# Reordering of the start-up phase: the first value-weight chunk's high/low split, the modulation accumulation, the PSUM evacuation order, the value-projection matmul order and filler matmuls

A Trainium2 kernel in raw Bass, reviewed for correctness before it was run.

## The reference

~~~python
import jax
import jax.numpy as jnp
from jax import lax
import numpy as np
D_MODEL = 1024
BATCH = 1
SEQ = 512
DEPTH = 1
CHUNK = 128
SGU_HEADS = 8
SGU_HEAD_DIM = D_MODEL // SGU_HEADS
SGU_WIDTH = SGU_HEADS * SGU_HEAD_DIM
POOL_WINDOWS = (2, 4, 8, 16)
POOL_GROUPS = len(POOL_WINDOWS)
POOL_WIDTH = D_MODEL
POOL_GROUP_DIM = POOL_WIDTH // POOL_GROUPS
N_BRANCHES = 2
SPLIT_SGU = 2 * SGU_WIDTH
SPLIT_POOL = SPLIT_SGU + POOL_WIDTH
IN_WIDTH = SPLIT_POOL + N_BRANCHES * D_MODEL
N_EXPERTS = 16
N_EXPERT_GROUPS = 4
EXPERTS_PER_GROUP = N_EXPERTS // N_EXPERT_GROUPS
TOP_K = 2
D_EXPERT = D_MODEL // 2
N_MOD = 6
EPS = 1e-6
kernel_name = 'hybrid_sgu_pool_grouped_moe_adaln'
def rmsnorm(x, g):
    xf = x.astype(jnp.float32)
    y = xf * lax.rsqrt(jnp.mean(xf * xf, axis=-1, keepdims=True) + EPS)
    return (y * g.astype(jnp.float32)).astype(x.dtype)
def layernorm(x, g):
    xf = x.astype(jnp.float32)
    xc = xf - jnp.mean(xf, axis=-1, keepdims=True)
    y = xc * lax.rsqrt(jnp.mean(xc * xc, axis=-1, keepdims=True) + EPS)
    return (y * g.astype(jnp.float32)).astype(x.dtype)
def modulate(h, shift, scale):
    return h * (1 + scale[:, None, :]) + shift[:, None, :]
def spatial_gating(z, v_g, w_s, b_s):
    u, v = jnp.split(z, 2, axis=-1)
    v = layernorm(v, v_g)
    B, S, _ = v.shape
    n_chunks = S // CHUNK
    v = v.reshape(B, n_chunks, CHUNK, SGU_HEADS, SGU_HEAD_DIM)
    causal = jnp.tril(jnp.ones((CHUNK, CHUNK), dtype=bool))
    w = jnp.where(causal[None], w_s, jnp.zeros((), w_s.dtype))
    s = jnp.einsum('hij,bnjhc->bnihc', w, v)
    s = s + jnp.swapaxes(b_s, 0, 1)[None, None, :, :, None]
    return u * s.reshape(B, S, SGU_WIDTH)
def multiscale_pool(p, w_pool, pool_scale):
    B, S, _ = p.shape
    pf = p.astype(jnp.float32)
    cs0 = jnp.pad(jnp.cumsum(pf, axis=1), ((0, 0), (1, 0), (0, 0)))
    pos = jnp.arange(1, S + 1)
    outs = []
    for gi, w in enumerate(POOL_WINDOWS):
        lo, hi = gi * POOL_GROUP_DIM, (gi + 1) * POOL_GROUP_DIM
        c_g = cs0[:, :, lo:hi]
        lagged = jnp.pad(c_g[:, :S - w + 1], ((0, 0), (w - 1, 0), (0, 0)))
        count = jnp.minimum(pos, w).astype(jnp.float32)[None, :, None]
        outs.append((c_g[:, 1:] - lagged) / count - pf[:, :, lo:hi])
    pooled = jnp.stack(outs, axis=2).astype(p.dtype)
    mixed = jnp.einsum('bsgc,gcd->bsgd', pooled, w_pool)
    return mixed.reshape(B, S, POOL_WIDTH) * pool_scale
def grouped_moe(h, router_w, router_bias, w_gate, w_up, w_down):
    B, S, D = h.shape
    t = h.reshape(-1, D)
    logits = jnp.dot(t.astype(jnp.float32), router_w.astype(jnp.float32))
    probs = jax.nn.softmax(logits, axis=-1)
    sel = (probs + router_bias.astype(jnp.float32)).reshape(-1, N_EXPERT_GROUPS, EXPERTS_PER_GROUP)
    group_score = jnp.sum(lax.top_k(sel, TOP_K)[0], axis=-1)
    g_idx = jnp.argmax(group_score, axis=-1)
    in_group = jnp.take_along_axis(sel, g_idx[:, None, None], axis=1)[:, 0]
    _, loc = lax.top_k(in_group, TOP_K)
    e_idx = g_idx[:, None] * EXPERTS_PER_GROUP + loc
    wts = jnp.take_along_axis(probs, e_idx, axis=1)
    wts = wts / jnp.sum(wts, axis=-1, keepdims=True)
    combine = jnp.einsum('tk,tke->te', wts,
                         jax.nn.one_hot(e_idx, N_EXPERTS, dtype=jnp.float32)).astype(h.dtype)
    g = jnp.einsum('td,edf->tef', t, w_gate)
    u = jnp.einsum('td,edf->tef', t, w_up)
    a = jax.nn.silu(g) * u * combine[:, :, None]
    y = jnp.einsum('tef,efd->td', a, w_down)
    return y.reshape(B, S, D)
def setup_inputs(seed: int = 0) -> dict:
    key = jax.random.key(seed)
    ks = jax.random.split(key, 24)
    f32 = jnp.float32
    nrm = lambda k, shape, s: jax.random.normal(k, shape, f32) * s
    L, D = DEPTH, D_MODEL
    return {
        'x': nrm(ks[0], (BATCH, SEQ, D), 1.0),
        'c': nrm(ks[1], (BATCH, D), 1.0),
        'w_ada': nrm(ks[2], (L, D, N_MOD * D), 0.5 * D ** -0.5),
        'b_ada': nrm(ks[3], (L, N_MOD * D), 0.02),
        'norm_mix_g': 1.0 + nrm(ks[4], (L, D), 0.02),
        'w_in': nrm(ks[5], (L, D, IN_WIDTH), D ** -0.5),
        'v_norm_g': 1.0 + nrm(ks[6], (L, SGU_WIDTH), 0.02),
        'sgu_w': nrm(ks[7], (L, SGU_HEADS, CHUNK, CHUNK), CHUNK ** -0.5),
        'sgu_b': 1.0 + nrm(ks[8], (L, SGU_HEADS, CHUNK), 0.1),
        'pool_w': nrm(ks[9], (L, POOL_GROUPS, POOL_GROUP_DIM, POOL_GROUP_DIM), POOL_GROUP_DIM ** -0.5),
        'pool_scale': 1.0 + nrm(ks[10], (L, POOL_WIDTH), 0.1),
        'w_branch_a': nrm(ks[11], (L, SGU_WIDTH, D), SGU_WIDTH ** -0.5),
        'w_branch_b': nrm(ks[12], (L, POOL_WIDTH, D), POOL_WIDTH ** -0.5),
        'w_out': nrm(ks[13], (L, D, D), D ** -0.5),
        'norm_ffn_g': 1.0 + nrm(ks[14], (L, D), 0.02),
        'router_w': nrm(ks[15], (D, N_EXPERTS), D ** -0.5),
        'router_bias': nrm(ks[16], (N_EXPERTS,), 0.01),
        'w_exp_gate': nrm(ks[17], (L, N_EXPERTS, D, D_EXPERT), D ** -0.5),
        'w_exp_up': nrm(ks[18], (L, N_EXPERTS, D, D_EXPERT), D ** -0.5),
        'w_exp_down': nrm(ks[19], (L, N_EXPERTS, D_EXPERT, D), D_EXPERT ** -0.5),
        'final_norm_g': 1.0 + nrm(ks[20], (D,), 0.02),
    }
def reference(x, c, w_ada, b_ada, norm_mix_g, w_in, v_norm_g, sgu_w, sgu_b, pool_w, pool_scale,
              w_branch_a, w_branch_b, w_out, norm_ffn_g, router_w, router_bias,
              w_exp_gate, w_exp_up, w_exp_down, final_norm_g):
    c_act = jax.nn.silu(c)
    for l in range(DEPTH):
        mod = jnp.dot(c_act, w_ada[l]) + b_ada[l]
        sh_m, sc_m, g_m, sh_f, sc_f, g_f = jnp.split(mod, N_MOD, axis=-1)
        h = modulate(rmsnorm(x, norm_mix_g[l]), sh_m, sc_m)
        z = jnp.einsum('bsd,de->bse', h, w_in[l])
        z_sgu, z_pool, z_gate = jnp.split(z, [SPLIT_SGU, SPLIT_POOL], axis=-1)
        y_a = spatial_gating(jax.nn.gelu(z_sgu), v_norm_g[l], sgu_w[l], sgu_b[l])
        y_b = multiscale_pool(z_pool, pool_w[l], pool_scale[l])
        gates = jax.nn.sigmoid(z_gate.astype(jnp.float32)).astype(x.dtype)
        gate_a, gate_b = jnp.split(gates, N_BRANCHES, axis=-1)
        merged = (gate_a * jnp.einsum('bsc,cd->bsd', y_a, w_branch_a[l])
                  + gate_b * jnp.einsum('bsc,cd->bsd', y_b, w_branch_b[l]))
        x = x + g_m[:, None, :] * jnp.einsum('bsd,de->bse', merged, w_out[l])
        hf = modulate(rmsnorm(x, norm_ffn_g[l]), sh_f, sc_f)
        x = x + g_f[:, None, :] * grouped_moe(hf, router_w, router_bias,
                                              w_exp_gate[l], w_exp_up[l], w_exp_down[l])
    return rmsnorm(x, final_norm_g)
_drawn_inputs = setup_inputs
def setup_inputs(seed=0):
    import zlib
    import numpy as np
    out = dict(_drawn_inputs(seed))
    spreads = {}
    factors = {'norm_mix_g': 6.159,
     'v_norm_g': 17.753,
     'final_norm_g': 8.116,
     'norm_ffn_g': 8.0,
     'router_bias': 4.248}
    for name, (base, spread) in spreads.items():
        noise = np.random.default_rng([zlib.crc32(name.encode()), seed]).standard_normal(out[name].shape)
        drawn = base * np.exp(spread * noise) if base else spread * noise
        out[name] = jnp.asarray(drawn.astype(out[name].dtype))
    for name, factor in factors.items():
        out[name] = (out[name] * factor).astype(out[name].dtype)
    return out
~~~

## The kernel before

This version passed the check below.

Parts that the change does not touch are left out, as marked.

~~~python
from contextlib import ExitStack
import concourse.bass as bass
from concourse import mybir
F32 = mybir.dt.float32
F32R = mybir.dt.float32r
I32 = mybir.dt.int32
ALU = mybir.AluOpType
ACT = mybir.ActivationFunctionType
AX_X = mybir.AxisListType.X
ds = bass.ds
P = 128
SEQ = 512
NT = SEQ // P
D = 1024
ND = D // P
NH = 8
E = 16
EG = 4
FE = D // 2
NF = FE // P
WINDOWS = (2, 4, 8, 16)
EPS = 1e-6
CH = 2048
CC = CH // ND
RING_A = 4
RING = 6
V0, U0, P0, G0, O0 = 0, 4, 8, 12, 28
M0 = 32
RAW_ADA = 8
RAW_V = 0
RAW_G = RAW_V + G0
ADA_PLACE = (0, 1, 3, 4, 6, 7, 9, 10)
V_PLACE = (2, 5, 8, 11)
V_SPLIT = (2, 3, 0, 1)
V_GROUPS = ((0, 0), (1, 0), (2, 0), (3, 0), (0, 1), (1, 1), (2, 1))
V_FIRST = V_GROUPS[2:] + V_GROUPS[:2]
MOD_BANK = 7
RAW_O = RAW_G + 32
TILES_MAX = E + 8
LAST_BANK = 2
LOGIT_BANK = (4, 1, 5, 6)
TURN_BANK = ((0, 1), (5, 0), (6, 2), (7, 3))
TAIL = 3
SKIP = 2048
LEAST = 1.1754943508222875e-38
FIN_X = (2, 4, 6, 8)
def tokens_moe_kernel(nc, A, out):
    w_ada = A["w_ada"][0].rearrange("(k p) n -> p k n", p=P)
    w_in = A["w_in"][0].rearrange("(k p) n -> p k n", p=P)
    w_a = A["w_branch_a"][0].rearrange("(k p) n -> p k n", p=P)
    w_b = A["w_branch_b"][0].rearrange("(k p) n -> p k n", p=P)
    w_out = A["w_out"][0].rearrange("(k p) n -> p k n", p=P)
    w_gate = A["w_exp_gate"][0].rearrange("e (k p) f -> e p k f", p=P)
    w_up = A["w_exp_up"][0].rearrange("e (k p) f -> e p k f", p=P)
# ... lines 55 to 57 left out
    hf_dram = nc.dram_tensor("hf_rows", (SEQ, D), F32, kind="Internal").ap()
    y_dram = nc.dram_tensor("expert_rows", (2 * SEQ, D), F32, kind="Internal").ap()
# ... lines 60 to 62 left out
    with ctx:
        def sb(name, shape, dt=F32):
            return ctx.enter_context(nc.sbuf_tensor(name, shape, dt))
        def sem(name):
            return ctx.enter_context(nc.semaphore(name))
        ps = ctx.enter_context(nc.psum_tensor("ps", [P, 8, 512], F32))
# ... lines 69 to 73 left out
        with nc.sbuf_tensor("below_kept", [P, 8 * CH], F32), nc.sbuf_tensor("xT_kept", [P, ND, SEQ], F32) as xT_kept:
            pass
        wsplit = sb("wsplit", [P, RING, 2, CH], F32R)
        with nc.sbuf_tensor("hT", [P, 2, ND, SEQ], F32R) as hT:
# ... lines 78 to 81 left out
        with nc.sbuf_tensor("below_tail", [P, 3 * D], F32), nc.sbuf_tensor("tail_sel", [P, TAIL, SEQ], F32R) as tail_sel:
            pass
        with nc.sbuf_tensor("below_sel", [P, 3 * D], F32), nc.sbuf_tensor("sel", [P, NT, P], F32R) as sel:
            pass
        with nc.sbuf_tensor("below_first", [P, D], F32), nc.sbuf_tensor("first_lo", [P, ND, P], F32R) as first_lo:
# ... lines 87 to 89 left out
        with nc.sbuf_tensor("first_hi", [P, ND, P], F32R) as first_hi:
# ... lines 91 to 223 left out
        def mix_lo(dve, V, i):
            for j in range(2):
                m = 2 * (3 - i) + j
                dve.wait_ge(yb_hi, 2 * i + j + 1)
                V.scalar_tensor_tensor(out=yb[:, 1, m, :], in0=ps[:, 2 * i + j, :], scalar=cols[:, 24 + m:25 + m],
                                       in1=yb[:, 0, m, :].bitcast(F32), op0=ALU.mult,
                                       op1=ALU.subtract).then_inc(yb_lo, 1)
        def turned(act, activation, t):
            for half in range(2):
# ... lines 233 to 237 left out
        block = ctx.enter_context(nc.Block())
        def split_slot(n):
            if n == M0 - 1:
                return 4
# ... lines 242 to 245 left out
            return n % 2 if n < M0 else (n - M0 + 2) % RING
        def raw_place(n):
            if n < U0:
                return V_PLACE[n] % RING_A, 16
# ... lines 250 to 257 left out
        def _(sp):
            def load(slot, src, k):
                sp.dma_start(raw[:, slot, :].rearrange("p (k n) -> p k n", k=k), src).then_inc(landed[slot], 16)
            for i, name in enumerate(("c", "norm_mix_g", "v_norm_g", "pool_scale")):
                sp.dma_start(rows_c[8 * i:8 * i + 8, :],
# ... lines 263 to 268 left out
            def load_ada(i):
                q, kh, slot = i // 2, i % 2, ADA_PLACE[i] % RING_A
                chunk = raw[:, slot, :].rearrange("p (k s n) -> p k s n", k=4, s=2)
                for part in range(2):
                    sp.dma_start(chunk[:, :, part, :],
                                 shift_scale[:, 4 * kh:4 * kh + 4, part, q * CC:(q + 1) * CC]).then_inc(ada_in[i], 16)
            def load_v(q):
                load(V_PLACE[q] % RING_A, w_in[:, 2 * q:2 * q + 2, D:2 * D], 2)
# ... lines 277 to 282 left out
            load_v(0)
            load_ada(2)
            sp.wait_ge(ada_used, 1)
            load_ada(3)
            sp.wait_ge(ada_used, 2)
            load_v(1)
            sp.wait_ge(lo_ready, 1)
            load_ada(4)
            sp.wait_ge(ada_used, 3)
            load_ada(5)
            sp.wait_ge(ada_used, 4)
            load_v(2)
            sp.wait_ge(lo_ready, 2)
            load_ada(6)
            sp.wait_ge(ada_used, 5)
            load_ada(7)
            sp.wait_ge(ada_used, 6)
            load_v(3)
            sp.wait_ge(zero_row, 1)
            for t in range(NT):
                sp.dma_start(y_pairs[t].rearrange("p (a n) -> p a n", n=D),
                             wsT.unsqueeze(1).broadcast_to([P, 2, D])).then_inc(y_zero, 16)
            sp.dma_start(wnat.rearrange("p (h j) -> p h j", h=NH),
                         A["sgu_w"][0].rearrange("h i j -> i h j")).then_inc(wnat_in, 16)
            for n in range(U0, G0):
                if n in (U0 + 1, U0 + 2):
                    sp.wait_ge(ada_used, n - U0 + 6)
                else:
                    sp.wait_ge(lo_ready, max(n - RING_A + 1, 3))
                if n < P0:
                    load(n % RING_A, w_in[:, :, (n - U0) * CC:(n - U0 + 1) * CC], ND)
                else:
                    g = 3 - (n - P0)
                    load(n % RING_A, w_in[:, :, 2 * D + g * CC:2 * D + (g + 1) * CC], ND)
            sp.wait_ge(s_mm, NH)
            sp.dma_start(raw[:, 4, :].rearrange("p (a n) -> p a n", n=256),
                         A["pool_w"][0].rearrange("g (k p) n -> p (g k) n", p=P)).then_inc(wpool_in, 16)
            with sp.Fori(0, 4) as q:
                for j, (w, c0) in enumerate(((w_in, 3 * D), (w_a, 0), (w_in, 4 * D), (w_b, 0))):
                    wait_reg(sp, lo_ready, q * 4 + (P0 + 1 + j))
                    wait_reg(sp, ada_used, q * 4 + (5 + j))
                    load(j, w[:, :, ds(q * CC + c0, CC)], ND)
                for j in range(4):
                    wait_reg(sp, lo_ready, q * 4 + (G0 + 1 + j))
                    load(j, w_ada[:, :, ds(q * (4 * CC) + (2 * D + j * CC), CC)], ND)
            for j in range(4):
                sp.wait_ge(ada_used, RAW_ADA + 12 + j + 1)
                half, kh = j % 2, j // 2
                load(j, w_out[:, 4 * kh:4 * kh + 4, half * 512:half * 512 + 512], 4)
            sp.wait_ge(m_lo, ND)
# ... lines 333 to 349 left out
            for c in range(2):
                sp.wait_ge(lo_ready, M0 + 3 + c)
                load(c + 4, w_down[0, :, 2 * c:2 * c + 2, :], 2)
            def part(i, table, chunks, source):
                new = sp.value_load(weights_of[0:1, 0, ds(table, 1)], min_val=0, max_val=1)
                again = sp.value_load(weights_of[0:1, 1, ds(table, 1)], min_val=0, max_val=1)
# ... lines 356 to 360 left out
                with sp.If(again > 0):
                    for c in chunks:
                        wait_reg(sp, lo_ready, i * 6 + (25 + c))
                        sp.dma_start(signal[:, c, :], A["router_bias"]).then_inc(landed[c], 16)
            sp.wait_ge(tiles_ready, 1)
            tiles = sp.value_load(expert_of[0:1, 31:32], min_val=0, max_val=7) + E
# ... lines 367 to 385 left out
        def _(pool):
            g = nc.gpsimd
            g.memset(wsT, 0.0).then_inc(zero_row, 1)
            g.memset(ident[:, :], 0.0)
            g.memset(ones[:, :], 1.0)
# ... lines 391 to 408 left out
            g.tensor_copy(tok_f[:, :], tok_i[:, :]).then_inc(consts, 1)
            pool.wait_ge(wnat_in, 16)
            w_ihj = wnat.rearrange("p (h j) -> p h j", h=NH)
            g.affine_select(out=w_ihj, in_=w_ihj, compare_op=ALU.is_ge, fill=0.0, base=0,
                            pattern=[[0, NH], [-1, P]], channel_multiplier=1).then_inc(causal, 1)
            for h in range(NH):
                pool.wait_ge(ya_hi, h + 1)
                g.tensor_tensor(ya[:, 1, h, :], u[:, h, :], ya[:, 0, h, :].bitcast(F32),
                                ALU.subtract).then_inc(ya_lo, 1)
            pool.wait_ge(mix_mm, NH)
            g.memset(macc_b, 0.0).then_inc(maccb_zero, 1)
            pool.wait_ge(maccb_zero, 1)
            pool.dma_start(macc_b[0:1, :], A["b_ada"][:, 2 * D:6 * D]).then_inc(bb_in, 16)
            def gather(j):
# ... lines 423 to 427 left out
                g.indirect_dma_start(out=hg, out_offset=None, in_=hf_dram,
                                     in_offset=bass.IndirectOffsetOnAxis(ap=tok_idx[:, 0:1], axis=0),
                                     bounds_check=SEQ - 1, oob_is_err=False).then_inc(gathered, 16)
            def scatter(j):
                wait_reg(pool, y_ready, j + 1)
                wait_reg(pool, dest_ready, j + 1)
                g.indirect_dma_start(out=y_dram, out_offset=bass.IndirectOffsetOnAxis(ap=dest_now[:, 0:1], axis=0),
                                     in_=y, in_offset=None, bounds_check=2 * SEQ - 1,
                                     oob_is_err=False).then_inc(scattered, 16)
            for c in range(2):
                pool.wait_ge(hi_ready, M0 + c + 1)
                pool.wait_ge(lo_ready, M0 + c)
                g.tensor_tensor(wsplit[:, c + 2, 1, :], raw[:, c + 2, :], wsplit[:, c + 2, 0, :].bitcast(F32),
                                ALU.subtract).then_inc(lo_ready, 1)
            pool.wait_ge(row_ready, 4)
            for t in range(NT - 1):
# ... lines 444 to 449 left out
            for j in range(4):
                gather(j)
            pool.wait_ge(y_zero, 16 * NT)
            scatter(0)
            pool.wait_ge(tiles_ready, 1)
# ... lines 455 to 461 left out
            for t in range(NT):
                pool.dma_start(x_tiles[:, t, :], y_pairs[t][:, 0:D], accum_op=ALU.add).then_inc(y_in[t], 16)
            for t in range(NT):
                pool.wait_ge(y_in[t], 16)
                pool.dma_start(x_tiles[:, t, :], y_pairs[t][:, D:2 * D], accum_op=ALU.add).then_inc(y_in[t], 16)
            pool.wait_ge(gfin_in, 16)
            for t in range(NT - 1):
# ... lines 469 to 471 left out
        def _(act):
            A_ = nc.scalar.activation
            def hi(n, slot, count, used=None):
                act.wait_ge(landed[slot], count)
                if used is not None:
                    act.wait_ge(chunk_used, used)
                A_(wsplit[:, n, 0, :], raw[:, slot, :], ACT.Copy).then_inc(hi_ready, 1)
            def root_table(use):
                A_(root[:, NT + use:NT + use + 1], eps_col[:, :], ACT.Sqrt)
            act.wait_ge(cols_ready, 1)
            A_(c_silu[:, :], cols[:, 0:ND], ACT.Silu).then_inc(c_ready, 1)
            act.wait_ge(consts, 1)
            root_table(0)
            def x_scaled(t):
                act.wait_ge(rms_ready, t - 1)
                A_(x_tiles[:, t, :], x_tiles[:, t, :], ACT.Copy, scale=stats[:, t:t + 1]).then_inc(xhat_late, 1)
            for t in range(NT):
                act.wait_ge(x_in[t], 16)
                if t:
                    act.wait_ge(squares, t)
                A_(raw[:, 5, 0:D], x_tiles[:, t, :], ACT.Square, accum_out=stats[:, t:t + 1]).then_inc(squares, 1)
                act.wait_ge(squares, t + 1)
                A_(root[:, t:t + 1], stats[:, t:t + 1], ACT.Sqrt, bias=eps_col[:, 0:1],
                   scale=1.0 / D).then_inc(x_rooted, 1)
            x_scaled(2)
            x_scaled(3)
            act.wait_ge(xT_t, NT)
            for b in (6, 4, 2):
                A_(xT_kept[:, b:b + 2, :], ps[:, b:b + 2, :], ACT.Copy).then_inc(xT_saved, 1)
            hi(split_slot(0), *raw_place(0))
            def x_block(k):
                return ps[:, k, :] if k < 2 else xT_kept[:, k, :]
            def h_quarter(q):
                act.wait_ge(gain_ready, q + 1)
                for k in (2 * q, 2 * q + 1):
                    if k >= 2:
                        act.wait_ge(xT_saved, 3)
                    A_(x_block(k), x_block(k), ACT.Identity, scale=gain[:, k:k + 1],
                       bias=mod_cols[:, k:k + 1]).then_inc(h_aff, 1)
                for k in (2 * q, 2 * q + 1):
                    act.wait_ge(h_aff, k + 1)
                    A_(hT[:, 0, k, :], x_block(k), ACT.Copy).then_inc(h_hi, 1)
            for q in range(4):
                h_quarter(q)
                if q < 3:
                    hi(split_slot(q + 1), *raw_place(q + 1))
            act.dma_start(router[:, :, :], A["router_w"].rearrange("(k p) e -> p k e", p=P)).then_inc(router_in, 16)
            act.dma_start(bias_row[:, :], A["router_bias"].partition_broadcast(P)).then_inc(bias_in, 16)
            hi(split_slot(U0), *raw_place(U0))
            act.wait_ge(h_lo, ND)
            hi(split_slot(U0 + 1), *raw_place(U0 + 1))
            for i, (t, half) in enumerate(V_GROUPS + ((3, 1),)):
                if i < 7:
                    act.wait_ge(v_mm, i + 1)
                else:
                    act.wait_ge(chunk_used, U0)
                b = 4 * half + t
                A_(v[:, t * D + half * 512:t * D + half * 512 + 512], ps[:, b, :],
                   ACT.Gelu_apprx_tanh, accum_out=stats[:, 8 + b:9 + b]).then_inc(v_gelu, 1)
            for n in range(U0, G0):
                if n > U0:
                    s, count = raw_place(n + 1) if n + 1 < G0 else (0, 16 * (RAW_G // RING_A + 1))
                    hi((n + 1) % 2, s, count, n if n + 1 >= P0 else U0)
# ... lines 535 to 541 left out
                if n == U0 + 1:
                    act.wait_ge(ws_t, 1)
                    act.wait_ge(y_zero, 16 * NT)
                    A_(wsT, ps[:, 6:8, :].rearrange("p b n -> p (b n)"), ACT.Copy).then_inc(ws_ready, 1)
                    act.wait_ge(ws_ready, 1)
                    act.dma_start(bsb, A["sgu_b"][0].rearrange("h i -> (h i)").partition_broadcast(P)).then_inc(bsb_in, 16)
# ... lines 548 to 561 left out
                if n >= P0:
                    i = n - P0
                    act.wait_ge(chunk_used, n + 1)
                    act.wait_ge(ya_lo, NH)
                    act.wait_ge(s_mm, NH)
                    for j in range(2):
                        if i:
# ... lines 569 to 572 left out
            with act.Fori(0, 4) as q:
                def hi_next(j):
                    act.wait_ge(landed[(j + 1) % 4], (q * 2 + (RAW_G // 4 + 1 + (2 if j == 3 else 0))) * 16)
                    act.wait_ge(chunk_used, q * 4 + (G0 + j))
                    A_(wsplit[:, (j + 1) % 2, 0, :], raw[:, (j + 1) % 4, :], ACT.Copy).then_inc(hi_ready, 1)
                hi_next(0)
                act.wait_ge(chunk_used, q * 4 + (G0 + 1))
# ... lines 580 to 588 left out
            for k in range(ND):
                act.wait_ge(merge_b, k + 1)
                A_(hT[:, 0, k, :], merged[:, k, :], ACT.Copy).then_inc(m_hi, 1)
            root_table(1)
            hi(split_slot(O0 + 1), *raw_place(O0 + 1), O0)
# ... lines 594 to 701 left out
        def _(dve):
            V = nc.vector
# ... lines 704 to 707 left out
            def done():
                dve.wait_ge(chain, steps[0])
            def lo(n, slot):
                V.tensor_tensor(wsplit[:, n, 1, :], raw[:, slot, :], wsplit[:, n, 0, :].bitcast(F32),
                                ALU.subtract).then_inc(lo_ready, 1)
            def lo_n(n, slot):
                dve.wait_ge(hi_ready, n + 1)
                lo(split_slot(n), slot)
            def inv_rms(col, n):
# ... lines 717 to 732 left out
            def root_inverse_1(t):
# ... lines 734 to 741 left out
                done()
            def ada(acc, slot, a):
                for k in range(ND):
                    ins = V.scalar_tensor_tensor(out=acc, in0=raw[:, slot, k * CC:(k + 1) * CC],
# ... lines 746 to 749 left out
                    else:
                        ins.then_inc(ada_used, 1)
            dve.wait_ge(cols_t, 1)
            V.tensor_copy(cols[:, :], ps[:, 7, 32:80]).then_inc(cols_ready, 1)
            dve.wait_ge(c_ready, 1)
            def x_inverse(t):
                m, half, z, q = stats[:, t:t + 1], nrm[:, 0:1], nrm[:, NT:NT + 1], nrm[:, 2 * NT:2 * NT + 1]
                dve.wait_ge(squares, t + 1)
                step(V.tensor_scalar(half, m, -0.5 / D, -0.5 * EPS, ALU.mult, ALU.add))
                dve.wait_ge(x_rooted, t + 1)
                step(V.reciprocal(z, root[:, t:t + 1]))
                done()
                step(V.scalar_tensor_tensor(out=q, in0=z, scalar=half, in1=z, op0=ALU.mult, op1=ALU.mult))
                done()
                ins = V.scalar_tensor_tensor(out=m, in0=q, scalar=1.5, in1=z, op0=ALU.add, op1=ALU.mult)
                if t < 2:
                    step(ins)
                    done()
                    V.tensor_scalar(x_tiles[:, t, :], x_tiles[:, t, :], m, None, ALU.mult).then_inc(xhat_ready, 1)
                else:
                    ins.then_inc(rms_ready, 1)
                    dve.wait_ge(rms_ready, t - 1)
            def ada_head(i):
                r, block = ADA_PLACE[i], i // 2
                acc = macc_a[:, block, :]
                dve.wait_ge(ada_in[i], 32)
                if i % 2:
                    dve.wait_ge(ada_used, i)
                for k in range(4):
                    w_k, c_k = raw[:, r % RING_A, k * 512:(k + 1) * 512], c_silu[:, 4 * (i % 2) + k:4 * (i % 2) + k + 1]
                    if k == 0 and i % 2 == 0:
                        ins = V.tensor_scalar(acc, w_k, c_k, None, ALU.mult)
                    else:
                        ins = V.scalar_tensor_tensor(out=acc, in0=w_k, scalar=c_k, in1=acc, op0=ALU.mult, op1=ALU.add)
                    if k < 3:
                        step(ins)
                        done()
                    else:
                        ins.then_inc(ada_used, 1)
            def modulation(q):
                c, c8 = slice(2 * q, 2 * q + 2), slice(8 + 2 * q, 10 + 2 * q)
                dve.wait_ge(mod_mm, q + 1)
                step(V.tensor_tensor(mod_cols[:, c8], ps[:, MOD_BANK, 2:4], cols[:, 40 + 2 * q:42 + 2 * q], ALU.add))
                step(V.tensor_tensor(mod_cols[:, c], ps[:, MOD_BANK, 0:2], cols[:, 32 + 2 * q:34 + 2 * q], ALU.add))
                done()
                V.scalar_tensor_tensor(out=gain[:, c], in0=mod_cols[:, c8], scalar=1.0, in1=cols[:, c8],
                                       op0=ALU.add, op1=ALU.mult).then_inc(gain_ready, 1)
            def h_low(k):
                dve.wait_ge(h_hi, k + 1)
                V.tensor_tensor(hT[:, 1, k, :], ps[:, k, :] if k < 2 else xT_kept[:, k, :],
                                hT[:, 0, k, :].bitcast(F32), ALU.subtract).then_inc(h_lo, 1)
            def first_lo_part(k):
                c, slot = slice(k * D, (k + 1) * D), raw_place(0)[0]
                V.tensor_tensor(wsplit[:, V_SPLIT[0], 1, c], raw[:, slot, c], wsplit[:, V_SPLIT[0], 0, c].bitcast(F32),
                                ALU.subtract).then_inc((lo_first, lo_ready)[k], 1)
            x_inverse(0)
            x_inverse(1)
            ada_head(0)
            x_inverse(2)
            x_inverse(3)
            ada_head(1)
            dve.wait_ge(consts, 2)
            step(V.reciprocal(inv_count[:, :], iota1[:, 0:16]))
            modulation(0)
            dve.wait_ge(hi_ready, 1)
            for k in range(2):
                first_lo_part(k)
                h_low(k)
            for q in range(1, 4):
                ada_head(2 * q)
                ada_head(2 * q + 1)
                dve.wait_ge(hi_ready, q + 1)
                low, high, slot = wsplit[:, V_SPLIT[q], 1, :], wsplit[:, V_SPLIT[q], 0, :].bitcast(F32), raw_place(q)[0]
                V.tensor_tensor(low[:, 0:D], raw[:, slot, 0:D], high[:, 0:D], ALU.subtract).then_inc(lo_first, 1)
                modulation(q)
                dve.wait_ge(lo_first, q + 1)
                V.tensor_tensor(low[:, D:2 * D], raw[:, slot, D:2 * D], high[:, D:2 * D],
                                ALU.subtract).then_inc(lo_ready, 1)
                h_low(2 * q)
                h_low(2 * q + 1)
            for n in range(V0, G0):
                if n >= U0 - 1:
                    lo_n(n + 1, (RAW_V + n + 1) % RING_A)
                if n == U0:
                    dve.wait_ge(v_gelu, 2 * NT)
                    step(V.tensor_tensor(stats[:, 16:20], stats[:, 8:12], stats[:, 12:16], ALU.add))
                    done()
                    step(V.tensor_scalar(stats[:, 16:20], stats[:, 16:20], 1.0 / D, None, ALU.mult))
                    done()
                    for t in range(NT):
                        V.tensor_scalar(v[:, t * D:(t + 1) * D], v[:, t * D:(t + 1) * D], stats[:, 16 + t:17 + t],
                                        None, ALU.subtract).then_inc(v_centred, 1)
                    dve.wait_ge(v_square, NT)
                    inv_rms(20, NT)
                    for t in range(NT):
                        V.tensor_scalar(v[:, t * D:(t + 1) * D], v[:, t * D:(t + 1) * D], stats[:, 20 + t:21 + t],
                                        None, ALU.mult).then_inc(v_ready, 1)
                if n == P0:
                    dve.wait_ge(bsb_in, 16)
                    for h in range(NH):
# ... lines 850 to 856 left out
                        V.tensor_tensor(u[:, h, :], ps[:, h, :], u[:, h, :], ALU.mult).then_inc(ya_f, 1)
                    dve.wait_ge(ya_lo, NH)
                    step(V.memset(z[0][:, 0:16], 0.0))
                    step(V.memset(z[1][:, 0:16], 0.0))
                    done()
                if n >= P0:
# ... lines 863 to 866 left out
                    for j in range(2):
# ... lines 868 to 883 left out
                        V.tensor_tensor(out_j[:, 0:w - 1], src[:, 16:16 + w - 1], z[j][:, 16:16 + w - 1],
                                        ALU.subtract).then_inc(pooled_ready, 1)
                        dve.wait_ge(pooled_ready, 2 * i + j + 1)
                if n > P0 + 1:
                    mix_lo(dve, V, n - P0 - 2)
            mix_lo(dve, V, 2)
            mix_lo(dve, V, 3)
            dve.wait_ge(mix_mm, NH)
            dve.wait_ge(bb_in, 16)
            def merged_lo(k):
                dve.wait_ge(m_hi, k + 1)
                V.tensor_tensor(hT[:, 1, k, :], merged[:, k, :], hT[:, 0, k, :].bitcast(F32),
                                ALU.subtract).then_inc(m_lo, 1)
            def gate_round(q, last=False):
                def lo_next(j):
                    dve.wait_ge(hi_ready, q * 4 + (G0 + j + 2))
                    lo((j + 1) % 2, (j + 1) % 4)
                def ada_next(j):
                    dve.wait_ge(landed[j], (q * 2 + (RAW_G // 4 + 2)) * 16)
                    ada(macc_b[:, ds(q * (4 * CC) + j * CC, CC)], j, q * 4 + j)
                lo_next(0)
# ... lines 905 to 1221 left out
            ins.then_inc(tail_sel_ready, 1)
            dve.wait_ge(hi_ready, tiles * 6 + 31)
            lo(0, 0)
            hidden(tiles - 1, tiles * 6 + 28)
            dve.wait_ge(hi_ready, tiles * 6 + 32)
            lo(1, 1)
            dve.wait_ge(aT_hi, tiles)
            V.tensor_tensor(aT_last[:, 1, :, :].rearrange("p k m -> p (k m)"), ps[:, 4, :],
                            aT_last[:, 0, :, :].rearrange("p k m -> p (k m)").bitcast(F32),
                            ALU.subtract).then_inc(aT_lo, 1)
            dve.wait_ge(tail_hi, 1)
            V.tensor_tensor(y_lo[0], y, y_hi[0].bitcast(F32), ALU.subtract).then_inc(tail_lo, 1)
            dve.wait_ge(chunk_used, tiles * 6 + 30)
            y_53 = ps[:, 5:7, :].rearrange("p b n -> p (b n)")
            V.scalar_tensor_tensor(out=y_53, in0=y_53, scalar=row_w[:, ds(tiles - 2, 1)], in1=gf, op0=ALU.mult,
                                   op1=ALU.mult).then_inc(y_ready, 1)
            dve.wait_ge(tail_hi, 2)
            V.tensor_tensor(y_lo[1], y_53, y_hi[1].bitcast(F32), ALU.subtract).then_inc(tail_lo, 1)
            for half in range(2):
                c = slice(half * 512, half * 512 + 512)
# ... lines 1242 to 1246 left out
                V.tensor_tensor(y_lo[2][:, c], ps[:, LAST_BANK + half, :], y_hi[2][:, c].bitcast(F32),
                                ALU.subtract).then_inc(tail_lo, 1)
            def final_sum(t, half, count):
                dve.wait_ge(tail_mm, count)
                dve.wait_ge(y_in[t], 32)
                x_h = x_tiles[:, t, half * 512:half * 512 + 512]
                V.tensor_tensor(x_h, pair[t][:, half, :], x_h, ALU.add).then_inc(fin_x, 1)
            def final_root(col, count):
                m, half = stats[:, col:col + 2], fin_half[:, col - 28:col - 26]
                z, z2, q = ps[:, 0, 0:2], nrm[:, col - 28:col - 26], ps[:, 0, 4:6]
                dve.wait_ge(rooted, NT - 1 + 2 * count)
                step(V.reciprocal(z, root[:, col - 28:col - 26]))
                step(V.reciprocal(z2, root[:, col - 28:col - 26]))
                done()
                step(V.tensor_tensor(q, z, z2, ALU.mult))
                done()
                dve.wait_ge(rooted, NT + 2 * count)
                step(V.tensor_tensor(q, q, half, ALU.mult))
                done()
                V.scalar_tensor_tensor(out=m, in0=q, scalar=1.5, in1=z2, op0=ALU.add,
                                       op1=ALU.mult).then_inc(fin_rms_ready, 1)
                dve.wait_ge(fin_rms_ready, count)
            for t in range(3):
                for half in range(2):
# ... lines 1271 to 1282 left out
                            ALU.mult).then_inc(fin_ready, 1)
        @block.tensor
        def _(pe):
            def three(out, w_hi, w_lo, m_hi_, m_lo_, first, last):
                nc.tensor.matmul(out, w_hi, m_hi_, start=first, stop=False)
                nc.tensor.matmul(out, w_hi, m_lo_, start=False, stop=False)
                return nc.tensor.matmul(out, w_lo, m_hi_, start=False, stop=last)
            pe.wait_ge(consts, 1)
            pe.wait_ge(rows_in, 80)
            nc.tensor.transpose(ps[:, 7, 32:80], rows_c, ident[0:48, 0:48]).then_inc(cols_t, 1)
            def mod_columns(q):
                pe.wait_ge(ada_used, 2 * q + 2)
                if q:
                    pe.wait_ge(gain_ready, q)
                for m in range(4):
                    mm = nc.tensor.matmul(ps[:, MOD_BANK, m:m + 1], macc_a[:, q, m * P:(m + 1) * P], ones[:, 0:1],
                                          start=True, stop=True)
                mm.then_inc(mod_mm, 1)
            pe.wait_ge(cols_ready, 1)
            for t in range(NT):
                if t < 2:
                    pe.wait_ge(xhat_ready, t + 1)
                else:
                    pe.wait_ge(xhat_late, t - 1)
                for k in range(ND):
                    mm = nc.tensor.transpose(ps[:, k, t * P:(t + 1) * P], x_tiles[:, t, k * P:(k + 1) * P], ident[:, :])
                mm.then_inc(xT_t, 1)
            pe.wait_ge(xT_saved, 1)
            mod_columns(0)
            def wblock(s, part, k, width):
                return wsplit[:, s, part, k * width:(k + 1) * width]
            def v_group(q, t, half, first=False):
                for k in range(2):
                    kk, c = 2 * q + k, k * D + half * 512
                    if first:
                        pe.wait_ge(h_lo, kk + 1)
                        if q == 0:
                            pe.wait_ge((lo_first, lo_ready)[k], 1)
                    mm = three(ps[:, 4 * half + t, :], hT[:, 0, kk, t * P:(t + 1) * P], hT[:, 1, kk, t * P:(t + 1) * P],
                               wsplit[:, V_SPLIT[q], 0, c:c + 512], wsplit[:, V_SPLIT[q], 1, c:c + 512],
                               kk == 0, kk == ND - 1)
                return mm
            def by_feature(s, moving, bank):
                for m in range(2):
                    for k in range(ND):
                        col = k * CC + m * P
                        w_hi, w_lo = wsplit[:, s, 0, col:col + P], wsplit[:, s, 1, col:col + P]
                        mm = three(ps[:, bank + m, :], w_hi, w_lo, moving[:, 0, k, :], moving[:, 1, k, :],
                                   k == 0, k == ND - 1)
                mm.then_inc(chunk_used, 1)
            pe.wait_ge(xT_saved, 3)
            for q in range(4):
                if q:
                    pe.wait_ge(lo_ready, q + 1)
                for i, (t, half) in enumerate(V_GROUPS if q else V_FIRST):
                    if i == 5 and q < 3:
                        mod_columns(q + 1)
                    mm = v_group(q, t, half, i == 0)
                    if q == 3:
                        mm.then_inc(v_mm, 1)
            pe.wait_ge(gain_ready, 4)
            for q in range(4):
                mm = v_group(q, 3, 1)
            mm.then_inc(chunk_used, 4)
            for n in range(U0, P0):
                pe.wait_ge(lo_ready, n + 1)
                pe.wait_ge(v_gelu, (2, 4, 8, 8)[n - U0])
                if n == U0 + 3:
                    pe.wait_ge(ws_ready, 1)
                by_feature(split_slot(n), hT, 2 * (n - U0))
                if n == U0:
                    pe.wait_ge(causal, 1)
                    pe.wait_ge(v_gelu, 2 * NT)
                    for h in range(NH):
                        mm = nc.tensor.transpose(ps[:, 6 + h // 4, (h % 4) * P:(h % 4 + 1) * P],
                                                 wnat[:, h * P:(h + 1) * P], ident[:, :])
                    mm.then_inc(ws_t, 1)
            pe.wait_ge(v_ready, NT)
            pe.wait_ge(ws_ready, 1)
            for h in range(NH):
                pe.wait_ge(u_ready, h + 1)
                for c in range(NT):
# ... lines 1365 to 1384 left out
            mix(3)
            pe.wait_ge(ya_lo, NH)
            with pe.Fori(0, 4) as q:
                for j in range(4):
                    pe.wait_ge(lo_ready, q * 4 + (G0 + j + 1))
                    pe.wait_ge(yb_lo, 2 * j + 2)
                    by_feature(j % 2, (hT, ya, hT, yb)[j], 2 * j)
            def row(b, bank):
                nc.tensor.matmul(ps[:, bank, :], ones[:, :], macc_b[:, b * 512:(b + 1) * 512],
                                 start=True, stop=True).then_inc(row_mm, 1)
            def out_tile(n, t):
                s, half, kh = split_slot(n), (n - O0) % 2, (n - O0) // 2
# ... lines 1397 to 1400 left out
                return mm
            pe.wait_ge(ada_used, RAW_ADA + 16)
            pe.wait_ge(merge_a, ND)
            for b in range(4):
# ... lines 1405 to 1436 left out
            for t in range(NT):
# ... lines 1438 to 1440 left out
                mm = out_tile(O0 + 2, t)
                mm.then_inc(o_tile if t < NT - 1 else chunk_used, 1)
                if t == 0:
                    pe.wait_ge(lo_ready, O0 + 4)
# ... lines 1445 to 1448 left out
                mm = out_tile(O0 + 3, t)
                mm.then_inc(o_tile if t < NT - 1 else chunk_used, 1)
            turn_tokens(2)
            logits(1)
            turn_tokens(3)
            logits(2)
            nc.tensor.matmul(ps[:, 2, 0:E], ones[:, :], shift_part[:, :], start=True, stop=True).then_inc(shift_mm, 1)
            logits(3)
            for half in range(2):
# ... lines 1458 to 1587 left out
_INS = ["x", "c", "w_ada", "b_ada", "norm_mix_g", "w_in", "v_norm_g", "sgu_w", "sgu_b", "pool_w", "pool_scale",
        "w_branch_a", "w_branch_b", "w_out", "norm_ffn_g", "router_w", "router_bias",
        "w_exp_gate", "w_exp_up", "w_exp_down", "final_norm_g"]
def kernel(**inputs):
# ... lines 1592 to 1597 left out
    for name in _INS:
        a = _np.ascontiguousarray(inputs[name])
        arrays[f"in_{name}"] = a
        aps[name] = nc.dram_tensor(f"in_{name}", a.shape, _mybir.dt.from_np(a.dtype), kind="ExternalInput").ap()
    out = nc.dram_tensor("out_0", (1, SEQ, D), F32, kind="ExternalOutput").ap()
# ... lines 1603 to 1606 left out
~~~

## The change

The change shortens the stretch from the transposed input to the first value-projection matmuls. The Vector engine now makes the high part of the first weight chunk in two halves, so ScalarE goes straight to the modulated activations and saves banks 2 and 3 later. TensorE starts on the banks that are already free, runs k = 0 over all seven groups before k = 1, and moves most of the (3, 1) group ahead of the last chunk. Filler products on the identity keep the PE array busy during waits, and the zero-fill of `y_dram` and the `sgu_w` load move behind two weight loads.

~~~diff
--- before.py
+++ after.py
@@ -32,9 +32,9 @@
 ADA_PLACE = (0, 1, 3, 4, 6, 7, 9, 10)
 V_PLACE = (2, 5, 8, 11)
 V_SPLIT = (2, 3, 0, 1)
 V_GROUPS = ((0, 0), (1, 0), (2, 0), (3, 0), (0, 1), (1, 1), (2, 1))
-V_FIRST = V_GROUPS[2:] + V_GROUPS[:2]
+V_FIRST = ((0, 1), (1, 1), (2, 1), (2, 0), (3, 0), (0, 0), (1, 0))
 MOD_BANK = 7
 RAW_O = RAW_G + 32
 TILES_MAX = E + 8
 LAST_BANK = 2
@@ -297,21 +297,22 @@
             sp.wait_ge(ada_used, 5)
             load_ada(7)
             sp.wait_ge(ada_used, 6)
             load_v(3)
-            sp.wait_ge(zero_row, 1)
-            for t in range(NT):
-                sp.dma_start(y_pairs[t].rearrange("p (a n) -> p a n", n=D),
-                             wsT.unsqueeze(1).broadcast_to([P, 2, D])).then_inc(y_zero, 16)
-            sp.dma_start(wnat.rearrange("p (h j) -> p h j", h=NH),
-                         A["sgu_w"][0].rearrange("h i j -> i h j")).then_inc(wnat_in, 16)
             for n in range(U0, G0):
                 if n in (U0 + 1, U0 + 2):
                     sp.wait_ge(ada_used, n - U0 + 6)
                 else:
                     sp.wait_ge(lo_ready, max(n - RING_A + 1, 3))
                 if n < P0:
                     load(n % RING_A, w_in[:, :, (n - U0) * CC:(n - U0 + 1) * CC], ND)
+                    if n == U0 + 1:
+                        sp.wait_ge(zero_row, 1)
+                        for t in range(NT):
+                            sp.dma_start(y_pairs[t].rearrange("p (a n) -> p a n", n=D),
+                                         wsT.unsqueeze(1).broadcast_to([P, 2, D])).then_inc(y_zero, 16)
+                        sp.dma_start(wnat.rearrange("p (h j) -> p h j", h=NH),
+                                     A["sgu_w"][0].rearrange("h i j -> i h j")).then_inc(wnat_in, 16)
                 else:
                     g = 3 - (n - P0)
                     load(n % RING_A, w_in[:, :, 2 * D + g * CC:2 * D + (g + 1) * CC], ND)
             sp.wait_ge(s_mm, NH)
@@ -495,11 +496,12 @@
                    scale=1.0 / D).then_inc(x_rooted, 1)
             x_scaled(2)
             x_scaled(3)
             act.wait_ge(xT_t, NT)
-            for b in (6, 4, 2):
+            def x_saved(b):
                 A_(xT_kept[:, b:b + 2, :], ps[:, b:b + 2, :], ACT.Copy).then_inc(xT_saved, 1)
-            hi(split_slot(0), *raw_place(0))
+            x_saved(6)
+            x_saved(4)
             def x_block(k):
                 return ps[:, k, :] if k < 2 else xT_kept[:, k, :]
             def h_quarter(q):
                 act.wait_ge(gain_ready, q + 1)
@@ -507,13 +509,14 @@
                     if k >= 2:
                         act.wait_ge(xT_saved, 3)
                     A_(x_block(k), x_block(k), ACT.Identity, scale=gain[:, k:k + 1],
                        bias=mod_cols[:, k:k + 1]).then_inc(h_aff, 1)
-                for k in (2 * q, 2 * q + 1):
                     act.wait_ge(h_aff, k + 1)
                     A_(hT[:, 0, k, :], x_block(k), ACT.Copy).then_inc(h_hi, 1)
             for q in range(4):
                 h_quarter(q)
+                if q == 0:
+                    x_saved(2)
                 if q < 3:
                     hi(split_slot(q + 1), *raw_place(q + 1))
             act.dma_start(router[:, :, :], A["router_w"].rearrange("(k p) e -> p k e", p=P)).then_inc(router_in, 16)
             act.dma_start(bias_row[:, :], A["router_bias"].partition_broadcast(P)).then_inc(bias_in, 16)
@@ -768,23 +771,27 @@
                     V.tensor_scalar(x_tiles[:, t, :], x_tiles[:, t, :], m, None, ALU.mult).then_inc(xhat_ready, 1)
                 else:
                     ins.then_inc(rms_ready, 1)
                     dve.wait_ge(rms_ready, t - 1)
-            def ada_head(i):
+            def ada_head(i, steps_of=range(4)):
                 r, block = ADA_PLACE[i], i // 2
                 acc = macc_a[:, block, :]
-                dve.wait_ge(ada_in[i], 32)
-                if i % 2:
-                    dve.wait_ge(ada_used, i)
-                for k in range(4):
+                if 0 in steps_of:
+                    dve.wait_ge(ada_in[i], 32)
+                    if i % 2:
+                        dve.wait_ge(ada_used, i)
+                else:
+                    done()
+                for k in steps_of:
                     w_k, c_k = raw[:, r % RING_A, k * 512:(k + 1) * 512], c_silu[:, 4 * (i % 2) + k:4 * (i % 2) + k + 1]
                     if k == 0 and i % 2 == 0:
                         ins = V.tensor_scalar(acc, w_k, c_k, None, ALU.mult)
                     else:
                         ins = V.scalar_tensor_tensor(out=acc, in0=w_k, scalar=c_k, in1=acc, op0=ALU.mult, op1=ALU.add)
                     if k < 3:
                         step(ins)
-                        done()
+                        if k != steps_of[-1]:
+                            done()
                     else:
                         ins.then_inc(ada_used, 1)
             def modulation(q):
                 c, c8 = slice(2 * q, 2 * q + 2), slice(8 + 2 * q, 10 + 2 * q)
@@ -797,35 +804,43 @@
             def h_low(k):
                 dve.wait_ge(h_hi, k + 1)
                 V.tensor_tensor(hT[:, 1, k, :], ps[:, k, :] if k < 2 else xT_kept[:, k, :],
                                 hT[:, 0, k, :].bitcast(F32), ALU.subtract).then_inc(h_lo, 1)
-            def first_lo_part(k):
-                c, slot = slice(k * D, (k + 1) * D), raw_place(0)[0]
-                V.tensor_tensor(wsplit[:, V_SPLIT[0], 1, c], raw[:, slot, c], wsplit[:, V_SPLIT[0], 0, c].bitcast(F32),
-                                ALU.subtract).then_inc((lo_first, lo_ready)[k], 1)
+            def v_half(q, part, half):
+                return wsplit[:, V_SPLIT[q], part, half * D:half * D + D]
+            def v_hi(half):
+                return V.tensor_copy(v_half(0, 0, half), raw[:, raw_place(0)[0], half * D:half * D + D])
+            def v_lo(q, half):
+                V.tensor_tensor(v_half(q, 1, half), raw[:, raw_place(q)[0], half * D:half * D + D],
+                                v_half(q, 0, half).bitcast(F32), ALU.subtract).then_inc((lo_first, lo_ready)[half], 1)
             x_inverse(0)
             x_inverse(1)
             ada_head(0)
             x_inverse(2)
             x_inverse(3)
-            ada_head(1)
             dve.wait_ge(consts, 2)
             step(V.reciprocal(inv_count[:, :], iota1[:, 0:16]))
+            ada_head(1)
+            dve.wait_ge(landed[raw_place(0)[0]], raw_place(0)[1])
+            step(v_hi(0))
             modulation(0)
+            v_hi(1).then_inc(hi_ready, 1)
+            done()
+            v_lo(0, 0)
+            h_low(0)
             dve.wait_ge(hi_ready, 1)
-            for k in range(2):
-                first_lo_part(k)
-                h_low(k)
+            v_lo(0, 1)
+            h_low(1)
             for q in range(1, 4):
-                ada_head(2 * q)
+                ada_head(2 * q, range(4) if q == 1 else range(1, 4))
                 ada_head(2 * q + 1)
                 dve.wait_ge(hi_ready, q + 1)
-                low, high, slot = wsplit[:, V_SPLIT[q], 1, :], wsplit[:, V_SPLIT[q], 0, :].bitcast(F32), raw_place(q)[0]
-                V.tensor_tensor(low[:, 0:D], raw[:, slot, 0:D], high[:, 0:D], ALU.subtract).then_inc(lo_first, 1)
+                v_lo(q, 0)
                 modulation(q)
                 dve.wait_ge(lo_first, q + 1)
-                V.tensor_tensor(low[:, D:2 * D], raw[:, slot, D:2 * D], high[:, D:2 * D],
-                                ALU.subtract).then_inc(lo_ready, 1)
+                v_lo(q, 1)
+                if q < 3:
+                    ada_head(2 * q + 2, range(1))
                 h_low(2 * q)
                 h_low(2 * q + 1)
             for n in range(V0, G0):
                 if n >= U0 - 1:
@@ -1297,54 +1312,69 @@
                 for m in range(4):
                     mm = nc.tensor.matmul(ps[:, MOD_BANK, m:m + 1], macc_a[:, q, m * P:(m + 1) * P], ones[:, 0:1],
                                           start=True, stop=True)
                 mm.then_inc(mod_mm, 1)
+            def idle_products(count, bank, column):
+                for i in range(count):
+                    nc.tensor.matmul(ps[:, bank, column:column + P], ident[:, :], ident[:, :], start=True, stop=True)
             pe.wait_ge(cols_ready, 1)
             for t in range(NT):
+                idle_products((12, 3, 16, 0)[t], 3, 3 * P)
                 if t < 2:
                     pe.wait_ge(xhat_ready, t + 1)
                 else:
                     pe.wait_ge(xhat_late, t - 1)
                 for k in range(ND):
                     mm = nc.tensor.transpose(ps[:, k, t * P:(t + 1) * P], x_tiles[:, t, k * P:(k + 1) * P], ident[:, :])
                 mm.then_inc(xT_t, 1)
             pe.wait_ge(xT_saved, 1)
+            idle_products(2, MOD_BANK, P)
             mod_columns(0)
+            idle_products(10, 6, 0)
             def wblock(s, part, k, width):
                 return wsplit[:, s, part, k * width:(k + 1) * width]
-            def v_group(q, t, half, first=False):
-                for k in range(2):
-                    kk, c = 2 * q + k, k * D + half * 512
-                    if first:
-                        pe.wait_ge(h_lo, kk + 1)
-                        if q == 0:
-                            pe.wait_ge((lo_first, lo_ready)[k], 1)
-                    mm = three(ps[:, 4 * half + t, :], hT[:, 0, kk, t * P:(t + 1) * P], hT[:, 1, kk, t * P:(t + 1) * P],
-                               wsplit[:, V_SPLIT[q], 0, c:c + 512], wsplit[:, V_SPLIT[q], 1, c:c + 512],
-                               kk == 0, kk == ND - 1)
-                return mm
+            def v_block(q, k, t, half):
+                kk, c = 2 * q + k, k * D + half * 512
+                return three(ps[:, 4 * half + t, :], hT[:, 0, kk, t * P:(t + 1) * P], hT[:, 1, kk, t * P:(t + 1) * P],
+                             wsplit[:, V_SPLIT[q], 0, c:c + 512], wsplit[:, V_SPLIT[q], 1, c:c + 512],
+                             kk == 0, kk == ND - 1)
+            def v_group(q, t, half):
+                v_block(q, 0, t, half)
+                return v_block(q, 1, t, half)
             def by_feature(s, moving, bank):
                 for m in range(2):
                     for k in range(ND):
                         col = k * CC + m * P
                         w_hi, w_lo = wsplit[:, s, 0, col:col + P], wsplit[:, s, 1, col:col + P]
                         mm = three(ps[:, bank + m, :], w_hi, w_lo, moving[:, 0, k, :], moving[:, 1, k, :],
                                    k == 0, k == ND - 1)
                 mm.then_inc(chunk_used, 1)
-            pe.wait_ge(xT_saved, 3)
-            for q in range(4):
-                if q:
-                    pe.wait_ge(lo_ready, q + 1)
-                for i, (t, half) in enumerate(V_GROUPS if q else V_FIRST):
+            pe.wait_ge(xT_saved, 2)
+            for k in range(2):
+                pe.wait_ge(h_lo, k + 1)
+                pe.wait_ge((lo_first, lo_ready)[k], 1)
+                for i, (t, half) in enumerate(V_FIRST):
+                    if k == 0 and (t, half) == (2, 0):
+                        pe.wait_ge(xT_saved, 3)
+                    if k == 0 and (t, half) == (1, 0):
+                        pe.wait_ge(h_lo, 2)
+                    if k == 1 and i == 5:
+                        mod_columns(1)
+                    v_block(0, k, t, half)
+            for q in range(1, 4):
+                if q == 3:
+                    pe.wait_ge(gain_ready, 4)
+                    for q31 in range(3):
+                        v_group(q31, 3, 1)
+                pe.wait_ge(lo_ready, q + 1)
+                pe.wait_ge(h_lo, 2 * q + 2)
+                for i, (t, half) in enumerate(V_GROUPS):
                     if i == 5 and q < 3:
                         mod_columns(q + 1)
-                    mm = v_group(q, t, half, i == 0)
+                    mm = v_group(q, t, half)
                     if q == 3:
                         mm.then_inc(v_mm, 1)
-            pe.wait_ge(gain_ready, 4)
-            for q in range(4):
-                mm = v_group(q, 3, 1)
-            mm.then_inc(chunk_used, 4)
+            v_group(3, 3, 1).then_inc(chunk_used, 4)
             for n in range(U0, P0):
                 pe.wait_ge(lo_ready, n + 1)
                 pe.wait_ge(v_gelu, (2, 4, 8, 8)[n - U0])
                 if n == U0 + 3:
~~~

## The check

The check is the build for the chip, then a run in the instruction-level simulator with its race detector on. The run must end, and the outputs must be finite and agree with the reference within bounds. The ways it can end:

A. it passes
B. a data race: two accesses to the same memory (SBUF, PSUM or DRAM) that nothing orders, a PSUM bank conflict among them
C. a semaphore race: a wait that different increments can meet, or an increment or clear that is not ordered with a wait and can change what the wait sees
D. deadlock or hang: instructions wait on each other for ever, whether the build finds the cycle, the simulator stops, or the run times out
E. NaN or inf turns up in an output or on the way
F. wrong values: finite, but they differ from the reference by more than the check allows
G. a read of memory that was never written or still holds another tile's data, or an access out of bounds
H. the build refuses the kernel: no space, an operand or instruction that the hardware rules do not allow, or a check of the builder such as low-precision accumulation
I. the chip stops the program with an error

## The review, before the run

**PSUM banks.** The filler in bank 3, columns 384:512, runs only before the t = 3 transposes overwrite it (counts 12, 3, 16, 0), and ScalarE reads nothing before `xT_t` reaches 4. The fillers in banks 7 and 6 follow `pe.wait_ge(xT_saved, 1)`, which `x_saved(6)` meets once both banks are copied. While DVE reads the modulation columns in bank 7, PE writes bank 6. Safe.

`V_FIRST` uses banks 4, 5, 6, 2, 3, 0, 1:
- Banks 4 to 6 need `xT_saved` 2, which is waited on.
- Banks 2 and 3 need `xT_saved` 3, waited on at (2, 0).
- Bank 0 needs `h_lo` 1 and bank 1 needs `h_lo` 2, both waited on.

Each bank's start flag falls on `kk == 0`. Bank 7 as group (3, 1) starts after `gain_ready` 4, when no modulation read remains. Safe.

**ScalarE.** Each Identity is followed by `act.wait_ge(h_aff, k + 1)` and its copy. `x_saved(2)` precedes the k = 2 use, which waits for `xT_saved` 3. Safe.

**`ada_head` split.** `range(1)` steps the chain without waiting. The later `range(1, 4)` call opens with `done()`. Only k = 3 increments `ada_used`, so there are still eight increments. `ada_head(4, range(1))` needs `ada_in[4]`, which SP issues after `lo_ready` 1, and `ada_head(6, range(1))` needs `lo_ready` 2. Both are already met. No cycle.

**`mod_columns`.** They run at q = 0 (k = 1, i = 5), q = 1 and q = 2, waiting for `ada_used` 4, 6 and 8 and `gain_ready` 1, 2 and 3. DVE supplies each before it waits for `mod_mm` 2, 3 and 4. No deadlock.

**SP reorder.** `wnat_in` and `y_zero` are still waited on by Pool and ScalarE. Moving these DMAs behind `ada_used` 7 makes no cycle, because PE asks for `causal` only after its U0 product. Raw slots 0 to 3 keep their reuse guards.

**`chunk_used`.** It still rises by 4 after the last (3, 1) product. `v_mm` still gets seven increments in `V_GROUPS` order.

**Numerics.** The high half now comes from `V.tensor_copy` into float32r instead of an ACT Copy. The low half subtracts what was actually stored. A small risk.

**`hi_ready`, the least trusted place.** In the shown code all its increments came from ScalarE, in chunk order. Now the first is `v_hi(1).then_inc(hi_ready, 1)` on DVE, and the following ones are still ScalarE's `hi(split_slot(q + 1), ...)`. DVE then runs `dve.wait_ge(hi_ready, 1)` to guard `v_lo(0, 1)`, which reads what `v_hi(1)` wrote.

Nothing orders ScalarE's first increment after DVE's:
- ScalarE's `hi(split_slot(1))` waits for `gain_ready` 1, incremented by the instruction before `v_hi(1)`.
- It waits for `landed[1]`, whose load needs only `ada_used` 2, from `ada_head(1)`, earlier still.
- Its other waits in `h_quarter(0)` are on its own `h_aff`.
- The `done()` after `v_hi(1)` counts only `chain`, which `v_hi(1)` does not increment.

So the value 1 can formally come from ScalarE's chunk 1 instead of `v_hi(1)`. In likely timing DVE is first: one 1024-wide copy against four 512-wide activations, a bank save and a 2048-wide copy. That is timing, not ordering. The thresholds 2 to 4 are not ambiguous, since later ScalarE increments sit behind `gain_ready` 2 and up.

Elsewhere the kernel avoids this pattern. `xhat_ready` and `xhat_late` are split by engine, and Pool's additions to `lo_ready` first wait for `lo_ready` at `M0 + c`. A detector that checks which increments can meet a wait should object here. One that follows only the order that occurred would accept it.

Chances: A 37%, B 6%, C 49%, D 2%, E 1%, F 2%, G 1%, H 1%, I 1%.

Forecast: C

## The result

The version failed with a semaphore race.

~~~text
SemaphoreRace: Activation (I-708) increments semaphore 127:hi_ready from 1 to 2 and is not ordered after DVE (I-1268)'s wait for it >= 1, which can be met by DVE (I-1262) (incremented it to 1) and also by this update: on hardware the wait may pass after either.
~~~

## The repair

A later version passed the same check. Against the failing version:

~~~diff
--- before.py
+++ after.py
@@ -821,19 +821,19 @@
             step(V.reciprocal(inv_count[:, :], iota1[:, 0:16]))
             ada_head(1)
             dve.wait_ge(landed[raw_place(0)[0]], raw_place(0)[1])
             step(v_hi(0))
             modulation(0)
             v_hi(1).then_inc(hi_ready, 1)
             done()
             v_lo(0, 0)
             h_low(0)
-            dve.wait_ge(hi_ready, 1)
+            dve.wait_ge(lo_first, 1)
             v_lo(0, 1)
             h_low(1)
             for q in range(1, 4):
                 ada_head(2 * q, range(4) if q == 1 else range(1, 4))
                 ada_head(2 * q + 1)
                 dve.wait_ge(hi_ready, q + 1)
                 v_lo(q, 0)
                 modulation(q)
                 dve.wait_ge(lo_first, q + 1)
~~~

## Why

**The fault.** Before the change, every increment of `hi_ready` in the printed code came from ScalarE, through `hi(...)` and later `hi_next(...)`, in chunk order. A wait for 1 could pass late, after the second increment, but the first had then happened as well.

The change drops `hi(split_slot(0), *raw_place(0))` from ScalarE. The high half of the first chunk is now made on the Vector engine, in two parts, and the second part ends with `v_hi(1).then_inc(hi_ready, 1)`. ScalarE's first increment is now `hi(split_slot(1), ...)`, reached with q = 0 in `for q in range(4)`. `hi_ready` therefore has two producers, and the Vector engine still waits on it for 1:

`dve.wait_ge(hi_ready, 1)` followed by `v_lo(0, 1)`.

**The message.** In the printed Vector code this is the only wait on `hi_ready` for 1. The loop waits for `q + 1`, at least 2, and `lo_n` waits for more. So I-1268 carries this wait. I-1262 is `v_hi(1)`, the only `hi_ready` increment from the Vector engine in the printed code. I-708 takes the count from 1 to 2, so it is ScalarE's first increment.

ScalarE's path to I-708 depends on:
- `gain_ready` 1, incremented by the last instruction of `modulation(0)`, directly before `v_hi(1)`;
- `landed[1]`, for a load that SP issues once `ada_used` is 2, from `ada_head(1)`, which is earlier still;
- its own `h_aff` increments, and its place in ScalarE's queue behind `x_saved(2)`.

None of these lies behind the Vector engine's wait for 1. The value 1 can thus be reached by `v_hi(1)` or by chunk 1's copy. In the simulated run `v_hi(1)` came first, and the tool objected to the order that was possible. The `done()` after `v_hi(1)` does not help, because it waits on `chain`, which `v_hi(1)` does not increment.

**The repair.** It is one line: `dve.wait_ge(hi_ready, 1)` becomes `dve.wait_ge(lo_first, 1)`. `lo_first` is incremented by `v_lo(q, 0)` alone in the printed code, always on the Vector engine. The second increment, `v_lo(1, 0)`, stands later in that engine's own stream than the wait, so only `v_lo(0, 0)` can meet the threshold of 1. `v_lo(0, 0)` is queued after `v_hi(1)` on an in-order engine, so its completion is taken to stand for that of `v_hi(1)` as well, which the passing check accepts. On that reading the wait still covers the write that `v_lo(0, 1)` reads, so this is more than a way to quiet the checker.

`v_hi(1)` keeps its increment of `hi_ready`, and it must, because the later thresholds count it. The wait for 2, at q = 1, is unambiguous. ScalarE's second increment needs `gain_ready` 2, which comes from `modulation(1)`, behind that wait. The value 2 therefore needs one increment from each engine.

Nothing else differs between the failing and the passing version. The filler matmuls, the new `V_FIRST` order, the split of `ada_head`, the moved DMAs and the later `x_saved(2)` all stayed, and the check passed with them.

**Not settled.** Removing the wait altogether, or giving `v_hi(1)` a semaphore of its own, was not run.

## On a chip

Harm on a chip is unlikely: even if ScalarE's increment met the wait, `v_hi(1)` stands earlier in the Vector engine's own queue, with `v_lo(0, 0)` and `h_low(0)` between it and `v_lo(0, 1)`. This rests on the code order and on the Trainium skill's "VectorE: DVE Perf Modes" page, which measured, for the cases it tried, that one intervening Vector operation removes the stale same-engine read; this kernel's own case was not run on a chip.

## The review in hindsight

The forecast and the cause were both right. The deciding step was to list who increments `hi_ready` after the change, and then to trace what ScalarE needs before its first increment: "Nothing orders ScalarE's first increment after DVE's". Noting that the `done()` after `v_hi(1)` counts only `chain` closed the one line that looks like protection. The review also kept likely timing apart from ordering, which is the distinction the tool's message makes.

The tool words the condition slightly differently: the second increment is not ordered after the wait, where the review asked for order after the first increment. Here ScalarE's increment fails both tests, so the argument holds. The review left open whether the detector considers possible orders or only the one that occurred; the message answers that it considers possible ones.

## What to carry to other kernels

When work moves from one engine to another, list every semaphore that the moved instruction increments and check whether the engine that did it before still increments the same one. A threshold that was safe with one in-order producer can become ambiguous with two; for each wait, check whether every increment beyond those that the threshold counts is ordered after the wait or after all the increments that it counts. Going through the thresholds one by one shows which are affected: here only the wait for 1 was, while the wait for 2 needed both engines. A wait on a semaphore that only one engine's compute instructions increment, in program order, avoids this ambiguity; whether the increment it waits for covers the write that is read next still has to be checked.
